# A change to a kernel

A Trainium2 kernel in Tile. Each change is traced through the code before it is run; then its result is given, and at the end why.

## The inputs

From the reference program:

~~~python
D_MODEL = 1024
BATCH = 1
SEQ = 512
DEPTH = 2
CHUNK = 64
N_MIXERS = 2
N_MAMBA = (DEPTH + 1) // 2
N_RWKV = DEPTH // 2
N_VRES = max(N_RWKV - 1, 0)
D_FF = 2816
FFN_HALF = 0.5
NORM_EPS = 1e-6
N_NORMS = 6
M_EXPAND = 2
M_D_INNER = M_EXPAND * D_MODEL
M_HEADDIM = 64
M_HEADS = M_D_INNER // M_HEADDIM
M_GROUPS = 8
M_HPG = M_HEADS // M_GROUPS
M_D_STATE = 128
M_D_CONV = 4
M_CONV_DIM = M_D_INNER + 2 * M_GROUPS * M_D_STATE
M_D_IN_PROJ = M_D_INNER + M_CONV_DIM + M_HEADS
M_DT_MIN = 0.001
M_DT_MAX = 0.1
M_NORM_EPS = 1e-5
R_HEAD = 64
R_HEADS = D_MODEL // R_HEAD
R_DECAY_LORA = 64
R_AAA_LORA = 64
R_MV_LORA = 32
R_GATE_LORA = 128
R_N_SHIFT = 6
R_LNX_EPS = 64e-5
R_L2_EPS = 1e-12
kernel_name = "hybrid_mamba2_rwkv7_macaron_sandwich"
_first_inputs = setup_inputs
_narrow_inputs = setup_inputs
~~~

The reference program's inputs, by name, type and shape:

~~~text
x: float32 [1, 512, 1024]
norms: float32 [2, 6, 1024]
ffn_w_in: float32 [2, 2, 1024, 5632]
ffn_w_out: float32 [2, 2, 2816, 1024]
m_in_proj: float32 [1, 1024, 6176]
m_conv_w: float32 [1, 4, 4096]
m_conv_b: float32 [1, 4096]
m_dt_bias: float32 [1, 32]
m_A_log: float32 [1, 32]
m_D: float32 [1, 32]
m_norm_w: float32 [1, 2048]
m_out_proj: float32 [1, 2048, 1024]
r_mix: float32 [1, 6, 1024]
r_w_rkv: float32 [1, 3, 1024, 1024]
r_w_o: float32 [1, 1024, 1024]
r_w0: float32 [1, 1024]
r_w1: float32 [1, 1024, 64]
r_w2: float32 [1, 64, 1024]
r_a0: float32 [1, 1024]
r_a1: float32 [1, 1024, 64]
r_a2: float32 [1, 64, 1024]
r_v0: float32 [0, 1024]
r_v1: float32 [0, 1024, 32]
r_v2: float32 [0, 32, 1024]
r_g1: float32 [1, 1024, 128]
r_g2: float32 [1, 128, 1024]
r_k_k: float32 [1, 1024]
r_k_a: float32 [1, 1024]
r_r_k: float32 [1, 16, 64]
r_lnx_w: float32 [1, 1024]
r_lnx_b: float32 [1, 1024]
~~~

## The kernel

This version passes the check below. Parts that the changes do not touch are left out, as marked.

~~~python
from contextlib import ExitStack
from itertools import chain
import numpy as np
import concourse.bass as bass
import concourse.bacc as bacc
import concourse.tile as tile
from concourse import mybir
from concourse.bass_utils import run_bass_kernel_spmd
F32 = mybir.dt.float32
F32R = mybir.dt.float32r
I32 = mybir.dt.int32
AF = mybir.ActivationFunctionType
# ... lines 13 to 16 left out
P = 128
T = 512
HT = 256
HALF = (slice(0, 256), slice(256, 512))
SLAB = 1024
D = 1024
KD = D // P
DFF = 2816
KF = DFF // P
EPS = 1e-6
MG = 8
MH = 32
MEPS = 1e-5
# ... lines 30 to 33 left out
V_NW = V_D + 16
V_DT = V_NW + 16
V_AL = V_DT + 1
V_MIX = V_AL + 32
# ... lines 38 to 44 left out
V_END = V_LB + 8
C_ID, C_ONE, C_TRI = 0, 128, 256
C_END = 384
R_SCAN, R_AB, R_G, R_BO, R_CM, R_SEL = 0, 512, 640, 1024, 1152, 1280
R_END = 1536
# ... lines 50 to 55 stand in the diff
        self.loaded, self.parts = [], []
        self.pos = 0
        self.lo_eng = nc.vector
        self.ahead, self.split_ahead = ahead, split_ahead
        self.limit = len(aps)
        self.hold = False
    def _load(self, upto):
        while len(self.loaded) < min(upto + 1, self.limit):
            ap = self.aps[len(self.loaded)]
            n = ap.shape[-1]
            t = self.raw.tile([P, SLAB], F32, tag="raw", name=f"raw{len(self.loaded)}")
            self.nc.sync.dma_start(t[:, :n], ap)
            self.loaded.append((t, n))
    def _split(self, upto):
        while len(self.parts) < min(upto + 1, self.limit):
            i = len(self.parts)
            self._load(i)
            t, n = self.loaded[i]
            hi = self.split.tile([P, SLAB], F32R, tag="whi", name=f"whi{i}")
            lo = self.split.tile([P, SLAB], F32R, tag="wlo", name=f"wlo{i}")
            self.nc.scalar.copy(hi[:, :n], t[:, :n])
            self.lo_eng.tensor_tensor(out=lo[:, :n], in0=t[:, :n], in1=hi[:, :n].bitcast(F32), op=ALU.subtract)
            self.parts.append((hi, lo))
    def pause_after(self, n):
        self.limit = self.pos + n
    def resume(self):
        self.limit = len(self.aps)
        self._load(self.pos + 3)
    def prefetch(self, i=None):
# ... lines 85 to 90 stand in the diff
        self.prefetch(i)
# ... lines 92 to 97 stand in the diff
        raise NotImplementedError
    def pre_x(self, hf, k):
        t, sl = self.t, HALF[hf]
        if hf == 0:
            if k == 0:
                self.x, self.sqs = [], []
                self.rs = t.slot("rs")
            self.x.append((t.slot("xh", F32R), t.slot("xl", F32R)))
        g = t.vec[:, self.gi * 8 + k: self.gi * 8 + k + 1]
        xh, xl = self.x[k]
        self.nc.scalar.mul(xh[:, sl], t.h[k][:, sl], g)
        t.stt(xl[:, sl], t.h[k][:, sl], g, xh[:, sl].bitcast(F32), ALU.mult, ALU.subtract)
    def ready(self, hf):
        self.sqs.append(self.t.squares(HALF[hf], KD))
# ... lines 112 to 118 stand in the diff
        raise NotImplementedError
class Trunk:
    def __init__(self, ctx, tc, ins, out, plan=("ffn0", "mamba", "ffn1", "ffn2", "rwkv", "ffn3")):
        nc = self.nc = tc.nc
        self.tc, self.ins = tc, ins
        self.const = ctx.enter_context(tc.tile_pool(name="const", bufs=1))
        self.small = ctx.enter_context(tc.tile_pool(name="small", bufs=4))
        self.ps = ctx.enter_context(tc.tile_pool(name="ps", bufs=8, space=PSUM))
        self.dram = ctx.enter_context(tc.tile_pool(name="dram", bufs=1, space=DRAM))
        raw = ctx.enter_context(tc.tile_pool(name="raw", bufs=4))
        split = ctx.enter_context(tc.tile_pool(name="split", bufs=8))
        self.slots = ctx.enter_context(tc.tile_pool(name="slots", bufs=56))
# ... lines 131 to 133 left out
        self.stream = Stream(nc, raw, split, [ap for s in stages for ap in s.slabs()])
        self.h = [self.slot("h") for _ in range(KD)]
        x = ins["x"].rearrange("p (k t) -> p k t", k=KD)
        self.vec = self.const.tile([P, V_END], F32, tag="vec", name="vec")
        self.cst = self.const.tile([P, C_END], F32, tag="cst", name="cst")
        nc.scalar.dma_start(self.vec, ins["vec"])
        for hf in range(2):
            for k in range(KD):
                (nc.scalar if k % 2 else nc.gpsimd).dma_start(self.h[k][:, HALF[hf]], x[:, k, HALF[hf]])
        nc.scalar.dma_start(self.cst, ins["cst"])
        self.ident = self.cst[:, C_ID:C_ID + P]
        self.ones = self.cst[:, C_ONE:C_ONE + P]
        self.tri = self.cst[:, C_TRI:C_TRI + P]
        self.new_rs()
        first = stages[0]
        for hf in range(2):
# ... lines 150 to 158 stand in the diff
        return self.slots.tile([P, T], dtype, tag="s", name=name)
    def bank(self, name):
        return self.ps.tile([P, T], F32, tag="ps", name=name)
    def mm(self, out, lhsT, rhs, start, stop=True):
        self.nc.tensor.matmul(out, lhsT, rhs, start=start, stop=stop, skip_group_check=True)
    def mm3(self, out, w, x, start, stop):
        self.mm(out, w[0], x[0], start, False)
        self.mm(out, w[0], x[1], False, False)
        self.mm(out, w[1], x[0], False, stop)
    def parts(self, t):
        hh, hl = self.slot("hh", F32R), self.slot("hl", F32R)
        self.nc.scalar.copy(hh, t)
        self.nc.vector.tensor_tensor(out=hl, in0=t, in1=hh.bitcast(F32), op=ALU.subtract)
        return hh, hl
    def tt(self, out, a, b, op, eng=None):
        (eng or self.nc.vector).tensor_tensor(out=out, in0=a, in1=b, op=op)
    def stt(self, out, a, s, b, op0, op1):
        self.nc.vector.scalar_tensor_tensor(out=out, in0=a, scalar=s, in1=b, op0=op0, op1=op1)
# ... lines 177 to 191 left out
    def row_sums(self, ssq, nb, acc=None):
        acc = self.rs_bank if acc is None else acc
        for b in range(nb):
            for j, s in enumerate(ssq):
                self.mm(acc[:, b:b + 1], s[:, b * P:(b + 1) * P], self.ones[:, 0:1],
                        start=(b == 0 and j == 0), stop=(j == len(ssq) - 1))
    def row_rstd(self, nb, mean, eps, acc=None):
        acc = self.rs_bank if acc is None else acc
        ms = self.small.tile([P, 32], F32, tag="ms", name="ms")[:, :nb]
        self.nc.vector.tensor_scalar(out=ms, in0=acc[:, :nb], scalar1=mean, scalar2=eps, op0=ALU.mult, op1=ALU.add)
        r = self.small.tile([P, 32], F32, tag="rr", name="rr")[:, :nb]
        self.rsqrt(r, ms)
        return r
    def row_spread(self, r, nb, rb=None):
        rb = self.rs_bank[:, HT:] if rb is None else rb
        for b in range(nb):
            self.mm(rb[:, b * P:(b + 1) * P], r[:, b:b + 1].broadcast_to([P, P]), self.ident, start=(b == 0))
        return rb
    def squares(self, sl, step):
        res = []
        for k in range(KD):
            s2 = self.slot("sq")[:, :HT]
            self.nc.scalar.square(s2, self.h[k][:, sl])
            if k % step:
                self.tt(res[-1], res[-1], s2, ALU.add, self.nc.gpsimd)
# ... lines 217 to 252 stand in the diff
            nc.scalar.square(sq, a)
            if mp in (1, 2):
                self.tt(sqs[hf][0], sqs[hf][0], sq, ALU.add, nc.gpsimd)
            else:
                sqs[hf].append(sq)
            z = self.slot("tg")
            for j in range(2):
                g = self.vec[:, gi * 8 + 2 * mp + j:gi * 8 + 2 * mp + j + 1]
                v = slice(j * HT, (j + 1) * HT)
                nc.vector.tensor_scalar(out=z[:, v], in0=a[:, v], scalar1=g, scalar2=None, op0=ALU.mult)
            tg[hf].append(z)
        def norm(hf):
            self.row_sums([s[:, v] for s in sqs[hf] for v in HALF], 2)
            r = self.row_rstd(2, 1.0 / D / scale ** 2, EPS / scale ** 2)
            yield
            rb = self.row_spread(r, 2)
            for z in tg[hf]:
                v = z.rearrange("p (j t) -> p j t", j=2)
                self.tt(v, v, rb.unsqueeze(1).broadcast_to([P, 2, HT]), ALU.mult)
            yield
            for k in range(KD):
                h = self.h[k][:, HALF[hf]]
                self.tt(h, h, tg[hf][k // 2][:, HALF[k % 2]], ALU.add, nc.gpsimd if k % 2 else nc.vector)
# ... lines 276 to 297 stand in the diff
            step(ha, 2)
# ... lines 299 to 312 stand in the diff
        for k in range(KD):
            for o, w, c in outs:
                self.mm3(o, [a[:, c + k * step: c + k * step + m] for a in w], [a[:, t0:t0 + n] for a in x[k]],
                         first and k == 0, k == KD - 1)
class Output(Stage):
    def __init__(self, t, out):
        self.t, self.nc = t, t.nc
        self.o = out.rearrange("p (k t) -> p k t", k=KD)
    def pre_x(self, hf, k):
        (self.nc.sync if k % 2 else self.nc.scalar).dma_start(self.o[:, k, HALF[hf]], self.t.h[k][:, HALF[hf]])
    def ready(self, hf):
        pass
# ... lines 325 to 331 stand in the diff
        f = {0: 0, 4: 1, 6: 2, 10: 3}[self.gi]
        return [self.t.ins["win"][f, j] for j in range(2 * KF)] + [self.t.ins["wout"][f, j] for j in range(KF)]
    def head(self, hf):
        t = self.t
        if hf == 0:
            self.hw = [t.stream.get() for _ in range(2 * self.HEAD)]
            self.hb, self.hid = [], {}
        banks = [t.bank("head") for _ in range(self.HEAD)]
        self.hb.append(banks)
        for k in range(KD):
            for j in range(self.HEAD):
                for i in range(2):
                    ms = slice(k * P, (k + 1) * P)
                    t.mm3(banks[j][:, HALF[i]], [a[:, ms] for a in self.hw[2 * j + i]],
                          [a[:, HALF[hf]] for a in self.x[k]], k == 0 and i == 0, k == KD - 1)
            yield
    def gate(self, j, sl, n, gu):
# ... lines 349 to 352 left out
        t.tt(g, gu[0], self.rs[:, sl], ALU.mult)
        self.nc.scalar.activation(g, g, AF.Silu)
        t.tt(u, gu[1], self.rs[:, sl], ALU.mult)
        t.tt(self.hid[j][:, sl], g, u, ALU.mult)
    def body(self, nxt):
        t = self.t
        def gates(hf):
# ... lines 360 to 374 stand in the diff
    def slabs(self):
        ins = self.t.ins
        return [ins["mdt"]] + [ins["min"][j] for j in range(48)] + [ins["mout"][j] for j in range(16)]
    def head(self, hf):
        t = self.t
        if hf == 0:
            self.hw = [t.stream.get() for _ in range(3)]
            self.dtb, self.hb = t.bank("dt"), []
        b = t.bank("head")
        self.hb.append(b)
        for k in range(KD):
            x = [a[:, HALF[hf]] for a in self.x[k]]
            t.mm3(self.dtb[:MH, HALF[hf]], [a[:, k * MH:(k + 1) * MH] for a in self.hw[0]], x,
                  k == 0 and hf == 0, k == KD - 1)
            for i in range(2):
                t.mm3(b[:, HALF[i]], [a[:, k * P:(k + 1) * P] for a in self.hw[1 + i]], x,
                      k == 0 and i == 0, k == KD - 1)
            yield
    def softplus(self, out, x, n):
        t, nc = self.t, self.nc
        sm = lambda nm: t.small.tile([P, P], F32, tag="sp_" + nm, name=nm, bufs=1)[:, :n]
        e, s, q, p = sm("e"), sm("s"), sm("q"), sm("p")
        t.stt(e, x, -1.0, x, ALU.mult, ALU.max)
        nc.scalar.activation(e, e, AF.Exp, scale=-1.0)
        nc.vector.tensor_scalar(out=s, in0=e, scalar1=2.0, scalar2=None, op0=ALU.add)
        nc.vector.reciprocal(out=s, in_=s)
        t.tt(s, s, e, ALU.mult)
        t.tt(q, s, s, ALU.mult)
        nc.vector.tensor_scalar(out=p, in0=q, scalar1=1.0 / 17, scalar2=None, op0=ALU.mult)
        for d in (15, 13, 11, 9, 7, 5, 3):
            t.stt(p, p, 1.0 / d, q, ALU.add, ALU.mult)
        t.stt(p, p, 1.0, s, ALU.add, ALU.mult)
        nc.vector.tensor_scalar(out=e, in0=x, scalar1=0.0, scalar2=None, op0=ALU.max)
        t.stt(out, p, 2.0, e, ALU.mult, ALU.add)
    def body(self, nxt):
        t, nc = self.t, self.nc
        vec, rs = t.vec, self.rs
# ... lines 412 to 451 stand in the diff
            nc.scalar.activation(a, raw, AF.Identity, scale=w(3), bias=vec[:, V_CB + ti: V_CB + ti + 1])
            for s in (1, 2, 3):
# ... lines 454 to 506 stand in the diff
                px = t.bank("xT")
                for c in range(2):
                    for q, xf in enumerate((x0, x1)):
                        nc.tensor.transpose(px[:, (2 * c + q) * P:(2 * c + q + 1) * P],
                                            xf[:, (2 * cp + c) * P:(2 * cp + c + 1) * P], t.ident)
                a, b = t.slot("xd"), t.slot("xe")
                v = lambda z: z.rearrange("p (c h d) -> p c h d", c=2, h=4)
                bc = lambda z: z[:, 2 * cp:2 * cp + 2, hs].unsqueeze(3).broadcast_to([P, 2, 4, 64])
                t.tt(v(a), v(px), bc(dt3), ALU.mult)
# ... lines 516 to 530 stand in the diff
            for c in range(3):
                pst = t.bank("dS")
                t.mm(pst[:, :256], bt[:, c * P:(c + 1) * P], xe[c // 2][:, (c % 2) * 256:(c % 2 + 1) * 256], True)
                s = t.slot("S")[:, :256]
                if c == 0:
                    nc.scalar.copy(s, pst[:, :256])
                else:
                    v = lambda z: z.rearrange("p (h d) -> p h d", h=4)
                    t.tt(v(s), v(st[-1]), eend3[:, c, hs].unsqueeze(2).broadcast_to([P, 4, 64]), ALU.mult)
                    t.tt(s, s, pst[:, :256], ALU.add)
                st.append(s)
            yield
            ys, sqs = [], []
            for q, (xf, zf) in enumerate(((x0, z0), (x1, z1))):
                py = t.bank("y")
                for c in range(4):
                    for part in range(2):
                        if part and not c:
                            continue
                        for hh in range(2):
                            hl = 2 * q + hh
# ... lines 552 to 560 stand in the diff
                s2 = t.slot("sq")
# ... lines 562 to 596 stand in the diff
        (w1, a1, g1), (w2a2, g2) = ([ins[n][j] for j in range(c)] for n, c in (("rl1", 3), ("rl2", 2)))
        return k[:6] + [w1] + k[6:] + [a1, w2a2] + r + v + [g1] + [g2] + [ins["rwo"][j] for j in range(8)]
# ... lines 599 to 605 stand in the diff
        self.r = t.row_rstd(2, 1.0 / D, EPS)
    def mix(self, i, sl, xs, ks=range(KD)):
        t, prev = self.t, None
        a, b = max(sl.start, 1), sl.stop
        def split(k, m, x):
            self.nc.scalar.copy(x[0][:, sl], m[:, sl])
            t.tt(x[1][:, sl], m[:, sl], x[0][:, sl].bitcast(F32), ALU.subtract, self.nc.vector if k % 3 == 2 else self.nc.gpsimd)
        for k in ks:
            c, u, m = i * 8 + k, self.u[k], t.slot("xm")
            if len(xs) <= k:
                xs.append((t.slot("xmh", F32R), t.slot("xml", F32R)))
# ... lines 617 to 620 left out
            t.stt(m[:, a:b], u[:, a - 1:b - 1], t.vec[:, V_MIX + c:V_MIX + c + 1], m[:, a:b], ALU.mult, ALU.add)
            if prev:
                split(*prev)
            prev = k, m, xs[k]
            yield
        split(*prev)
    def head(self, hf):
        t = self.t
        sl = HALF[hf]
        if hf == 0:
            self.hw = [t.stream.get() for _ in range(self.HEAD)]
            self.om = t.small.tile([P, 48], F32, tag="om", name="om", bufs=1)
            self.nc.vector.tensor_scalar(out=self.om, in0=t.vec[:, V_MIX:V_MIX + 48], scalar1=-1.0, scalar2=1.0,
                                         op0=ALU.mult, op1=ALU.add)
            self.u = [t.slot("u") for _ in range(KD)]
            self.xk = []
            self.pk = [t.bank("pk") for _ in range(self.HEAD)]
        rb = t.row_spread(self.r, 2, t.bank("rows")[:, :HT])
        mx = self.mix(2, sl, self.xk)
        for k in range(KD):
            t.stt(self.u[k][:, sl], t.h[k][:, sl], t.vec[:, self.gi * 8 + k: self.gi * 8 + k + 1], rb, ALU.mult, ALU.mult)
            next(mx)
            if k:
                self.keys(hf, k - 1)
            yield
        next(mx, None)
        self.keys(hf, KD - 1)
# ... lines 648 to 652 left out
    def body(self, nxt):
        t, nc = self.t, self.nc
        vec = t.vec
# ... lines 656 to 674 left out
        sm = lambda nm, n: t.small.tile([P, n], F32, tag=nm, name=nm, bufs=1)
# ... lines 676 to 681 left out
        t.stream.split_ahead = 3
        t.stream.pause_after(25)
        def col_sums(acc, j, sq, nb, first):
            for b in range(nb):
                c = 2 * (nb * j + b)
                t.mm(acc[:, c:c + 2], sq[:, b * P:(b + 1) * P], sel, first and b == 0)
        def head_rows(out, r, j, nb):
            for b in range(nb):
                for h in range(2):
                    c = 2 * (nb * j + b) + h
                    t.mm(out[h * 64:h * 64 + 64, b * P:(b + 1) * P], r[:, c:c + 1].broadcast_to([P, 64]),
                         t.ident, b == 0)
            return out
        def key_out(i, bank):
            k, sq = t.slot("k"), t.slot("sq")
            nc.scalar.copy(k, bank)
            nc.scalar.activation(sq, bank, AF.Square, scale=ps(i, V_KK))
            nc.sync.dma_start(k_d[i], k)
            return sq
        def project(x):
            o = t.bank("pj")
            t.proj([(o, t.stream.get(), 0)], x, 0, T)
            return o
        def low(out, x, first, last):
            w = t.stream.get()
            for k in range(KD):
                t.mm3(out, [a[:, k * P:(k + 1) * P] for a in w], x[k], first and k == 0, last and k == KD - 1)
# ... lines 709 to 717 stand in the diff
        for i in range(4, 8):
            o = project(self.xk)
            for j in list(sqs):
                col_sums(kacc, j, sqs.pop(j), 4, j == 0)
            step(mx, 5)
# ... lines 723 to 725 left out
        col_sums(kacc, 7, sqs.pop(7), 4, False)
        low(pw, xa, False, True)
        step(mx, 3)
        hid = t.slot("lh")
        nc.scalar.activation(hid[0:64], pw[0:64], AF.Tanh)
        nc.scalar.copy(hid[64:P], pw[64:P])
        wah = t.parts(hid)
        nc.vector.tensor_scalar(out=kss, in0=kacc[:, :64], scalar1=1e-24, scalar2=None, op0=ALU.max)
        kr_n = sm("krn", 64)
        t.rsqrt(kr_n, kss)
        step(mx, 10)
        w2a2 = t.stream.get()
# ... lines 738 to 750 left out
        st, ks = {}, {}
# ... lines 752 to 760 left out
        def decay(i):
            sg, al, e, _ = st[i]
# ... lines 763 to 766 left out
        def operands(i):
            en, al, e, rows = st.pop(i)
            k = ks.pop(i)
            ar = t.stream.split.tile([P, SLAB], F32, tag="whi", name="ars")
# ... lines 771 to 789 left out
        def finish_ops(i, pr):
            ar, bk, e = st[i]
# ... lines 792 to 801 left out
        def keep(i, pm):
            gs = t.slot("gs")
            c4 = lambda z: z.rearrange("p (c t) -> p c t", c=4)
# ... lines 805 to 815 left out
            tm = [t.stream.raw.tile([P, 32, 32], F32, tag="raw", name="tm") for _ in range(2)]
# ... lines 817 to 837 left out
        ident = t.ident
        arb, tz, sb = [], [], []
        def buffers(gq):
            z2 = [t.stream.split.tile([P, SLAB], F32, tag=tag, name="arb") if gq else
                  t.stream.raw.tile([P, SLAB], F32, tag="raw", name="arb") for tag in ("whi", "wlo")]
# ... lines 843 to 851 left out
        def load(cq, gq):
            un = units[cq, gq] = {"ar": [], "bk": []}
            for j in range(2):
                for nm, src in (("ar", ard), ("bk", bkd)):
                    z = t.slot(nm)
                    nc.sync.dma_start(z.rearrange("p (i x) -> p i x", i=2), src[cq, gq, :, 2 * j:2 * j + 2, :])
                    un[nm].append(z)
            for il in range(4):
                for h in range(2):
                    hp = slice(64 * h, 64 * h + 64)
                    nc.sync.dma_start(arb[gq][il][hp].rearrange("p (c h t) -> p c h t", c=2, h=2)[:, :, h, :],
                                      ard[cq, gq, hp, il, :].rearrange("p (c t) -> p c t", c=2))
        def inverses(cq, gq):
            tzz = tz[gq]
            r11 = units[cq, gq]["r11"] = t.slot("r11")
            for c2 in range(2):
                ha = 1 - c2
# ... lines 869 to 874 left out
        def prep(cq, gq):
            un = units[cq, gq]
            ar, bk, bd, tzz = un["ar"], un.pop("bk"), arb[gq], tz[gq]
            un["tz"] = tzz
            gs = []
            g4 = [t.stream.split.tile([P, SLAB], F32, tag="whi" if gq else "wlo", name="G") for _ in range(2)]
# ... lines 881 to 896 left out
            for c2 in range(2):
                hv, ha = slice(c2 * 64, c2 * 64 + 64), slice(64 - c2 * 64, P - c2 * 64)
# ... lines 899 to 931 left out
            bt = []
            for c2 in range(2):
                pb = t.bank("bT")
# ... lines 935 to 941 left out
            pt = t.bank("T12")
# ... lines 943 to 959 left out
        vs, pr = [], None
# ... lines 961 to 963 left out
        for n in range(2 * NP):
# ... lines 965 to 981 left out
            if n < NP:
                pr = o
# ... lines 984 to 997 left out
            if n >= 2 * NP - 2:
                if n == 2 * NP - 2:
                    first = prep(0, 0)
                step(first, 3 if n % 2 else 2)
        for _ in inv:
# ... lines 1003 to 1012 left out
        def advance(cq, gq):
# ... lines 1014 to 1018 left out
            for c2 in range(2):
                n = 2 * cq + c2
                ha, hr = slice(64 - c2 * 64, P - c2 * 64), slice(c2 * 64, c2 * 64 + 64)
# ... lines 1022 to 1031 left out
                xs = t.slot("xs")
# ... lines 1033 to 1057 left out
        xo = []
        g2 = t.stream.get()
        def finish(hf):
            sl = HALF[hf]
            acc = t.bank("vacc")
# ... lines 1063 to 1070 left out
            ms, r = (t.small.tile([P, 32], F32, tag=nm, name=nm) for nm in ("ms", "rr"))
# ... lines 1072 to 1090 left out
        for _ in first:
            pass
        fin = finish(0)
        for j in range(NP - 1):
            if j + 2 < NP:
                load(*us[j + 2])
            if j:
                inverses(*us[j + 1])
            side = prep(*us[j + 1]) if j else second
            for n in advance(*us[j]):
                step(side, n)
                if j >= 4:
                    step(fin)
        t.stream.resume()
        for _ in fin:
            pass
        for i in range(NP):
            xo.append((t.slot("xmh", F32R), t.slot("xml", F32R)))
            split(i, HALF[0])
        def last():
            yield from advance(*us[-1])
            yield from finish(1)
            for k in range(KD):
# ... lines 1114 to 1120 stand in the diff
    a["x"] = f("x")[0].T.reshape(KD, P, T).transpose(1, 0, 2).reshape(P, KD * T)
    a["win"] = f("ffn_w_in").reshape(4, KD, P, 2, KF, P).transpose(0, 4, 3, 2, 1, 5).reshape(4, 2 * KF, P, KD * P)
    a["wout"] = f("ffn_w_out").reshape(4, KF, P, D)
    w = f("m_in_proj")[0]
    a["mdt"] = w[:, 6144:].reshape(KD, P, MH).transpose(1, 0, 2).reshape(P, KD * MH)
    tiles = w[:, :6144].reshape(KD, P, 48, P).transpose(2, 1, 0, 3)
    order = []
# ... lines 1128 to 1134 stand in the diff
    a["vec"] = np.concatenate([
        f("norms").reshape(12, KD, P).transpose(2, 0, 1).reshape(P, 96),
        f("m_conv_w")[0].reshape(4, 32, P).transpose(2, 1, 0).reshape(P, 128),
        col(f("m_conv_b")[0], 32),
        col(np.repeat(f("m_D")[0], 64), 16),
        col(f("m_norm_w")[0], 16),
        dtb,
        np.repeat(f("m_A_log"), P, axis=0),
        f("r_mix")[0].reshape(6, KD, P).transpose(2, 0, 1).reshape(P, 48),
        *[col(f(n)[0].reshape(-1), 8) for n in ("r_w0", "r_a0", "r_k_k", "r_k_a", "r_r_k", "r_lnx_w", "r_lnx_b")],
    ], axis=1)
    sl = lambda v: v.reshape(KD, P, -1).transpose(1, 0, 2).reshape(P, -1)
    z = np.zeros((D, 64), np.float32)
# ... lines 1148 to 1150 left out
    a["rkrv"] = w.reshape(3, KD, P, 8, P).transpose(0, 3, 2, 1, 4).reshape(24, P, KD * P)
    a["rwo"] = f("r_w_o")[0].reshape(8, P, D)
    i, j = np.arange(P)[:, None] % 64, np.arange(P)[None, :] % 64
    one = lambda m: m.astype(np.float32)
    strict, incl, same = one(i < j), one(i <= j), np.kron(np.eye(2), np.ones((64, 64))).astype(np.float32)
# ... lines 1156 to 1164 left out
        np.eye(P, dtype=np.float32), np.ones((P, P), np.float32), np.triu(np.ones((P, P), np.float32)),
# ... lines 1166 to 1178 left out
~~~

## The check

Each version is built for the chip and then run in the instruction-level simulator with its race detector on. The run must end, and the outputs must be finite and agree with the reference within bounds. A version can fail by a data race, a semaphore race, a deadlock, NaN or inf, wrong values, a read of memory that it has not written, or a refusal by the build. The simulator fills memory that was never written with NaN and refuses most reads of bytes that still belong to an earlier tile. Tile gives a tile its slot at its first write; tiles of one tag take their slots in the order in which the code first writes them, while other ready work may be reordered; a deadlock over slots is found when the kernel is built. The race detector takes semaphore waits and drains, with what follows from them, as order. Queue order serves between TensorE's matmuls and transposes, except in the row-tile case below; on another engine it does not order a compute instruction's write after an earlier compute instruction's read, whatever the distance. It also counts as data races, when nothing orders them, two engines on one PSUM bank and 32-partition quadrant, reads included; two matmuls from different row tiles of one tiling mode into one bank and quadrant; and two Pool instructions in which different Q7 cores both read or both write the same 16 partitions, the cores being counted from each operand's start partition. A wait on an engine's compute instruction covers its earlier compute instructions. Most reads of SBUF or PSUM bytes last written under another tensor's name are refused, padding included.

## Change 1, to the kernel above

~~~diff
--- before.py
+++ after.py
@@ -50,6 +50,9 @@
 NP = 8
 DECAY = float(np.exp(-0.5))
 REPS = 64e-5
+def step(g, n=1):
+    for _ in range(n):
+        next(g, None)
 class Stream:
     def __init__(self, nc, raw, split, aps, ahead=6, split_ahead=4):
         self.nc, self.raw, self.split, self.aps = nc, raw, split, aps
@@ -85,6 +88,8 @@
         i = self.pos - 1 if i is None else i
         self._load(i if self.hold else i + self.ahead)
         self._split(i if self.hold else i + self.split_ahead)
+    def load_ahead(self, n):
+        self._load(self.pos - 1 + n)
     def get(self):
         i = self.pos
         self.pos += 1
@@ -92,6 +97,7 @@
         return self.parts[i]
 class Stage:
     TAIL = 4
+    URGENT = False
     def __init__(self, t, gi, scale):
         self.t, self.nc, self.gi, self.scale = t, t.nc, gi, scale
     def slabs(self):
@@ -112,7 +118,10 @@
     def rms_rows(self, hf):
         t = self.t
         t.row_sums(self.sqs[hf], 2)
-        self.nc.scalar.copy(self.rs[:, HALF[hf]], t.row_spread(t.row_rstd(2, 1.0 / D, EPS), 2))
+        r = t.row_rstd(2, 1.0 / D, EPS)
+        yield
+        self.nc.scalar.copy(self.rs[:, HALF[hf]], t.row_spread(r, 2))
+        yield
     def head(self, hf):
         raise NotImplementedError
     def body(self, nxt):
@@ -150,9 +159,8 @@
             for k in range(KD):
                 first.pre_x(hf, k)
             first.ready(hf)
-            for k, _ in enumerate(first.head(hf)):
-                if hf and k == KD // 2:
-                    first.rms_rows(0)
+            for _ in first.head(hf):
+                pass
         for i, st in enumerate(stages):
             st.body(stages[i + 1] if i + 1 < len(stages) else Output(self, out))
     def slot(self, name, dtype=F32):
@@ -217,36 +225,38 @@
             else:
                 res.append(s2)
         return res
-    def out_phase(self, get, nk, gi, scale, nxt, tail=0, side=None):
+    def out_phase(self, get, nk, gi, scale, nxt, side=None, wide=False):
         nc = self.nc
-        tail = tail or nxt.TAIL
-        acc = [[self.bank(f"acc{hf}{mp}") for mp in range(4)] for hf in range(1 if side else 2)]
+        mps = range(2) if wide else range(4)
+        acc = [[self.bank(f"acc{hf}{mp}") for mp in mps] for hf in range(1 if side and not wide else 2)]
+        side = side or iter(())
         def mm(hf, m, k, w, x):
             o = acc[hf][m // 2][:, (m % 2) * HT:(m % 2 + 1) * HT]
-            ms = slice(m * P, (m + 1) * P)
-            self.mm3(o, [a[:, ms] for a in w], [a[:, HALF[hf]] for a in x], k == 0 and m % 2 == 0, k == nk - 1)
-        for k in range(nk - tail):
-            w = self.stream.get()
-            x = get(k)
-            for m in range(KD):
-                for hf in range(2):
-                    mm(hf, m, k, w, x)
-        ws, xs = [], []
-        for k in range(nk - tail, nk):
-            ws.append(self.stream.get())
+            c = (k % 2 * 4 + m % 4 if wide else m) * P
+            self.mm3(o, [a[:, c:c + P] for a in w], [a[:, HALF[hf]] for a in x], k == 0 and m % 2 == 0, k == nk - 1)
+        slab = lambda k: self.stream.get() if k % 2 == 0 or not wide else ws[-1]
+        ws, xs, last = [], [], []
+        tail = nk if len(acc) == 1 else 0 if wide else nxt.TAIL
+        for k in range(nk):
+            ws.append(slab(k))
             xs.append(get(k))
-            if side:
+            if k < nk - tail:
+                for m in range(2 * len(mps)):
+                    for hf in range(2):
+                        mm(hf, m, k, ws[-1], xs[-1])
+                step(side)
+            elif len(acc) == 1:
                 for m in range(KD):
                     mm(0, m, k, ws[-1], xs[-1])
-                    next(side, None)
-        if side:
-            for _ in side:
-                pass
-            acc.append([self.bank(f"acc1{mp}") for mp in range(4)])
-        def products(hf, mp):
-            for m in (2 * mp, 2 * mp + 1):
-                for i in range(tail):
-                    mm(hf, m, nk - tail + i, ws[i], xs[i])
+                    step(side)
+        for _ in side:
+            pass
+        def products(hf, mps, outer=False):
+            for i in (mps,) if outer else ((mp,) for mp in mps):
+                ms = [m for mp in i for m in (2 * mp, 2 * mp + 1)]
+                ks = range(0 if wide else nk - tail, nk)
+                for m, k in ((m, k) for k in ks for m in ms) if outer else ((m, k) for m in ms for k in ks):
+                    mm(hf, m, k, ws[k], xs[k])
         tg, sqs = [[], []], [[], []]
         def evac(hf, mp):
             a, sq = acc[hf][mp], self.slot("sq")
@@ -276,22 +286,41 @@
                 nxt.pre_x(hf, k)
                 if k % 2:
                     yield
-            nxt.ready(hf)
-            yield
-        def step(g, n=1):
-            for _ in range(n):
-                next(g, None)
+            if nxt.URGENT:
+                nxt.ready(hf)
+            yield
         with self.tc.manual_schedule(engines=ORDERED):
-            for mp in range(4):
-                if not side:
-                    products(0, mp)
+            if wide:
+                for hf in range(2):
+                    for mp in mps:
+                        evac(hf, mp)
+                    acc[hf] += [self.bank(f"acc{hf}{mp}") for mp in (2, 3)]
+                mps, ws[:] = (2, 3), []
+                self.stream.hold = True
+                for k in range(nk):
+                    ws.append(slab(k))
+                self.stream.load_ahead(4)
+            elif len(acc) == 1:
+                acc.append([self.bank(f"acc1{mp}") for mp in range(4)])
+            for mp in mps:
+                if tail < nk:
+                    products(0, (mp,))
                 evac(0, mp)
             self.new_rs()
             na = norm(0)
-            for mp in range(4):
-                products(1, mp)
-                step(na, (1, 1, 2, 2)[mp])
-                evac(1, mp)
+            if wide:
+                step(na)
+                products(1, mps, True)
+                self.stream.hold = False
+                self.stream.prefetch()
+                step(na, 5)
+                for mp in mps:
+                    evac(1, mp)
+            else:
+                for mp in mps:
+                    products(1, (mp,))
+                    step(na, (1, 1, 2, 2)[mp])
+                    evac(1, mp)
             self.stream.hold = True
             ha, nb = nxt.head(0), norm(1)
             step(na)
@@ -299,14 +328,14 @@
             step(nb)
             step(ha, 2)
             step(nb)
-            for _ in range(4):
+            for _ in range(5):
                 step(ha)
                 step(nb)
-            step(ha)
-            step(nb)
-            for k, _ in enumerate(nxt.head(1)):
-                if k == KD // 2:
-                    nxt.rms_rows(0)
+            if not nxt.URGENT:
+                nxt.ready(0)
+                nxt.ready(1)
+            for _ in nxt.head(1):
+                pass
             self.stream.hold = False
             self.stream.prefetch()
     def proj(self, outs, x, t0, n, m=P, step=P, first=True):
@@ -325,7 +354,7 @@
     def head(self, hf):
         return iter(())
     def rms_rows(self, hf):
-        pass
+        return iter(())
 class Ffn(Stage):
     HEAD = 2
     def slabs(self):
@@ -360,15 +389,19 @@
             for j in range(self.HEAD):
                 b = self.hb[hf][j]
                 self.gate(j, HALF[hf], HT, [b[:, HALF[0]], b[:, HALF[1]]])
+        for _ in self.rms_rows(0):
+            pass
         gates(0)
+        rows = self.rms_rows(1)
         for j in range(self.HEAD, KF):
             gu = []
             for i in range(2):
                 gu.append(t.bank("gu"))
                 t.proj([(gu[i], t.stream.get(), 0)], self.x, 0, T)
-                if j == self.HEAD and i == 0:
-                    self.rms_rows(1)
-                    gates(1)
+                if j == self.HEAD:
+                    step(rows)
+                    if i:
+                        gates(1)
             self.gate(j, slice(0, T), T, gu)
         t.out_phase(lambda k: t.parts(self.hid[k]), KF, self.gi + 1, self.scale, nxt)
 class Mamba(Stage):
@@ -412,40 +445,47 @@
         sm = lambda nm: t.small.tile([P, P], F32, tag="m_" + nm, name=nm, bufs=1)
         rows_d = t.dram.tile([2, MH, T], F32, tag="mrows", name="mrows")
         yn_d = t.dram.tile([2 * MG, P, T], F32, tag="myn", name="myn")
-        self.rms_rows(1)
-        dtr = t.slot("dtr")[:MH]
-        t.tt(dtr, self.dtb[:MH], rs[:MH], ALU.mult)
+        xdt, dt, da, ea, acum, ee, eend = (sm(n) for n in ("xdt", "dt", "da", "ea", "acum", "ee", "eend"))
+        c4 = lambda z: z.rearrange("p (c h) -> p c h", c=4)
+        acum3, ee3, eend3, dt3 = c4(acum), c4(ee), c4(eend), c4(dt)
         raw0 = [t.slot("raw") for _ in range(2)]
-        for i in range(2):
-            for hf in range(2):
-                t.tt(raw0[i][:, HALF[hf]], self.hb[hf][:, HALF[i]], rs[:, HALF[hf]], ALU.mult)
-        nc.vector.tensor_scalar(out=dtr, in0=dtr, scalar1=vec[:MH, V_DT:V_DT + 1], scalar2=None, op0=ALU.add)
-        pt = t.bank("dtT")
-        for c in range(4):
-            nc.tensor.transpose(pt[:, c * MH:(c + 1) * MH], dtr[:, c * P:(c + 1) * P], t.ident[:MH, :MH])
-        xdt, dt, da, ea, acum, ee, eend = (sm(n) for n in ("xdt", "dt", "da", "ea", "acum", "ee", "eend"))
-        nc.vector.tensor_copy(xdt, pt[:, :P])
-        self.softplus(dt, xdt, P)
-        nc.scalar.activation(ea[:, :MH], vec[:, V_AL:V_AL + MH], AF.Exp)
-        c4 = lambda z: z.rearrange("p (c h) -> p c h", c=4)
-        t.stt(c4(da), c4(dt), -1.0, ea[:, :MH].unsqueeze(1).broadcast_to([P, 4, MH]), ALU.mult, ALU.mult)
-        pa = t.bank("acum")
-        t.mm(pa[:, :P], t.tri, da, True)
-        t.mm(pa[:, P:2 * P], t.ones, da, False)
-        nc.vector.tensor_copy(acum, pa[:, :P])
-        t.tt(ee, pa[:, P:2 * P], acum, ALU.subtract)
-        nc.scalar.activation(ee, ee, AF.Exp)
-        nc.scalar.activation(eend, pa[:, P:2 * P], AF.Exp)
-        pr = t.bank("acumr")
-        for c in range(4):
-            t.mm(pr[:MH, c * P:(c + 1) * P], da[:, c * MH:(c + 1) * MH], t.tri, c == 0)
-        ar = t.slot("ar")
-        nc.vector.tensor_copy(ar[:MH], pr[:MH])
-        nc.sync.dma_start(rows_d[0], ar[:MH])
-        er = t.slot("er")
-        nc.scalar.activation(er[:MH], pr[:MH], AF.Exp)
-        nc.sync.dma_start(rows_d[1], er[:MH])
-        acum3, ee3, eend3, dt3 = c4(acum), c4(ee), c4(eend), c4(dt)
+        def times():
+            for _ in self.rms_rows(0):
+                pass
+            rows = self.rms_rows(1)
+            step(rows)
+            yield
+            step(rows)
+            for i in range(2):
+                for hf in range(2):
+                    t.tt(raw0[i][:, HALF[hf]], self.hb[hf][:, HALF[i]], rs[:, HALF[hf]], ALU.mult)
+            dtr = t.slot("dtr")[:MH]
+            t.tt(dtr, self.dtb[:MH], rs[:MH], ALU.mult)
+            nc.vector.tensor_scalar(out=dtr, in0=dtr, scalar1=vec[:MH, V_DT:V_DT + 1], scalar2=None, op0=ALU.add)
+            yield
+            pt = t.bank("dtT")
+            for c in range(4):
+                nc.tensor.transpose(pt[:, c * MH:(c + 1) * MH], dtr[:, c * P:(c + 1) * P], t.ident[:MH, :MH])
+            nc.vector.tensor_copy(xdt, pt[:, :P])
+            self.softplus(dt, xdt, P)
+            nc.scalar.activation(ea[:, :MH], vec[:, V_AL:V_AL + MH], AF.Exp)
+            t.stt(c4(da), c4(dt), -1.0, ea[:, :MH].unsqueeze(1).broadcast_to([P, 4, MH]), ALU.mult, ALU.mult)
+            yield
+            pa, pr = t.bank("acum"), t.bank("acumr")
+            t.mm(pa[:, :P], t.tri, da, True)
+            t.mm(pa[:, P:2 * P], t.ones, da, False)
+            for c in range(4):
+                t.mm(pr[:MH, c * P:(c + 1) * P], da[:, c * MH:(c + 1) * MH], t.tri, c == 0)
+            ar, er = t.slot("ar"), t.slot("er")
+            nc.vector.tensor_copy(ar[:MH], pr[:MH])
+            nc.sync.dma_start(rows_d[0], ar[:MH])
+            nc.scalar.activation(er[:MH], pr[:MH], AF.Exp)
+            nc.sync.dma_start(rows_d[1], er[:MH])
+            nc.vector.tensor_copy(acum, pa[:, :P])
+            t.tt(ee, pa[:, P:2 * P], acum, ALU.subtract)
+            nc.scalar.activation(ee, ee, AF.Exp)
+            nc.scalar.activation(eend, pa[:, P:2 * P], AF.Exp)
+            yield
         def conv(raw, ti):
             a = t.slot("conv")
             w = lambda j: vec[:, V_CW + ti * 4 + j: V_CW + ti * 4 + j + 1]
@@ -454,53 +494,33 @@
                 t.stt(a[:, s:], raw[:, :T - s], w(3 - s), a[:, s:], ALU.mult, ALU.add)
             nc.scalar.activation(a, a, AF.Silu)
             return a
-        def project(g):
-            res = []
-            for s in range(3):
-                if g == 0 and s == 0:
-                    raws = raw0
-                else:
-                    raws = []
-                    for i in range(2):
-                        o = t.bank("pj")
-                        t.proj([(o, t.stream.get(), 0)], self.x, 0, T)
-                        r = t.slot("raw")
-                        t.tt(r, o, rs, ALU.mult)
-                        raws.append(r)
-                        if i == 0:
-                            yield None
-                for i, r in enumerate(raws):
-                    if s == 0:
-                        res.append(conv(r, 16 + 8 * i + g))
-                    elif s == 1:
-                        res.append(conv(r, 2 * g + i))
-                    else:
-                        nc.scalar.activation(r, r, AF.Silu)
-                        res.append(r)
-                yield None
-            yield res
+        rows, erows = {}, {}
+        def load(g):
+            rows[g], erows[g] = [], []
+            for h in range(4 * g, 4 * g + 4):
+                for i, lst in ((0, rows), (1, erows)):
+                    lst[g].append(t.slot("row"))
+                    nc.sync.dma_start(lst[g][-1], rows_d[i, h:h + 1, :].broadcast_to([P, T]))
         def ssd(g, Bf, Cf, x0, x1, z0, z1):
             heads = range(4 * g, 4 * g + 4)
             hs = slice(4 * g, 4 * g + 4)
-            rows, erows = [], []
-            for h in heads:
-                r, e = t.slot("row"), t.slot("erow")
-                nc.sync.dma_start(r, rows_d[0, h:h + 1, :].broadcast_to([P, T]))
-                nc.sync.dma_start(e, rows_d[1, h:h + 1, :].broadcast_to([P, T]))
-                rows.append(r)
-                erows.append(e)
-            pb = t.bank("BT")
+            rw, er = rows.pop(g), erows.pop(g)
+            v4 = lambda z: z.rearrange("p (c i) -> p c i", c=4)
+            pb, pcb = t.bank("BT"), t.bank("CB")
             for c in range(4):
                 nc.tensor.transpose(pb[:, c * P:(c + 1) * P], Bf[:, c * P:(c + 1) * P], t.ident)
-            bt = t.slot("bt")
-            nc.scalar.copy(bt, pb)
-            pcb = t.bank("CB")
             for c in range(4):
                 cs = slice(c * P, (c + 1) * P)
                 t.mm(pcb[:, cs], Bf[:, cs], Cf[:, cs], c == 0)
-            cb = t.slot("cb")
-            v4 = lambda z: z.rearrange("p (c i) -> p c i", c=4)
+            bt, cb = t.slot("bt"), t.slot("cb")
+            nc.scalar.copy(bt, pb)
             t.tt(v4(cb), v4(pcb), t.tri.unsqueeze(1).broadcast_to([P, 4, P]), ALU.mult)
+            for hl, h in enumerate(heads):
+                r = rw[hl]
+                for c in range(4):
+                    nc.vector.tensor_scalar(out=r[:, c * P:(c + 1) * P], in0=r[:, c * P:(c + 1) * P],
+                                            scalar1=acum3[:, c, h:h + 1], scalar2=0.0, op0=ALU.subtract, op1=ALU.min)
+                nc.scalar.activation(r, r, AF.Exp)
             yield
             xd, xe = [], []
             for cp in range(2):
@@ -516,15 +536,8 @@
                 t.tt(v(b), v(a), bc(ee3), ALU.mult, nc.gpsimd)
                 xd.append(a)
                 xe.append(b)
-            for hl, h in enumerate(heads):
-                r = rows[hl]
-                for c in range(4):
-                    nc.vector.tensor_scalar(out=r[:, c * P:(c + 1) * P], in0=r[:, c * P:(c + 1) * P],
-                                            scalar1=acum3[:, c, h:h + 1], scalar2=0.0, op0=ALU.subtract, op1=ALU.min)
-                t.tt(erows[hl], erows[hl], Cf, ALU.mult, nc.gpsimd)
-            for r in rows:
-                nc.scalar.activation(r, r, AF.Exp)
-            for r in rows:
+            for r, e in zip(rw, er):
+                t.tt(e, e, Cf, ALU.mult, nc.gpsimd)
                 t.tt(r, r, cb, ALU.mult)
             yield
             st = []
@@ -552,9 +565,9 @@
                             o = py[64 * hh:64 * hh + 64, c * P:(c + 1) * P]
                             if part == 0:
                                 t.mm(o, xd[c // 2][:, (c % 2) * 256 + hl * 64:(c % 2) * 256 + hl * 64 + 64],
-                                        rows[hl][:, c * P:(c + 1) * P], c == 0, c == 0)
+                                     rw[hl][:, c * P:(c + 1) * P], c == 0, c == 0)
                             else:
-                                t.mm(o, st[c - 1][:, hl * 64:hl * 64 + 64], erows[hl][:, c * P:(c + 1) * P], False)
+                                t.mm(o, st[c - 1][:, hl * 64:hl * 64 + 64], er[hl][:, c * P:(c + 1) * P], False)
                 y = t.slot("y")
                 t.stt(y, xf, vec[:, V_D + 2 * g + q: V_D + 2 * g + q + 1], py, ALU.mult, ALU.add)
                 t.tt(y, y, zf, ALU.mult, nc.gpsimd)
@@ -562,35 +575,56 @@
                 nc.scalar.square(s2, y)
                 ys.append(y)
                 sqs.append(s2)
-                yield
+            if g + 1 < MG:
+                load(g + 1)
             t.tt(sqs[0], sqs[0], sqs[1], ALU.add, nc.gpsimd)
             yield
             ga = t.bank("g_acc")
             t.row_sums([sqs[0]], 4, ga)
-            rb = t.row_spread(t.row_rstd(4, 1.0 / 256, MEPS, ga), 4, t.bank("g_rb"))
+            r = t.row_rstd(4, 1.0 / 256, MEPS, ga)
+            yield
+            rb = t.row_spread(r, 4, t.bank("g_rb"))
             for q in range(2):
                 nw = vec[:, V_NW + 2 * g + q: V_NW + 2 * g + q + 1]
                 t.stt(ys[q], ys[q], nw, rb, ALU.mult, ALU.mult)
                 nc.sync.dma_start(yn_d[2 * g + q], ys[q])
             yield
-        prev = None
-        for g in range(MG + 1):
-            cur = None
-            if g < MG:
-                for cur in project(g):
-                    if prev is not None:
-                        next(prev, None)
-            if prev is not None:
-                for _ in prev:
+        back, o, feats = times(), None, {0: list(raw0)}
+        for n in range(2, 6 * MG + 1):
+            g, s = divmod(n - 1, 6)
+            last, o = o, None
+            if n < 6:
+                o = t.bank("pj")
+                t.proj([(o, t.stream.get(), 0)], self.x, 0, T)
+                step(back)
+            if last is not None:
+                r = t.slot("raw")
+                t.tt(r, last, rs, ALU.mult)
+                feats[g].append(r)
+            if s == 5:
+                for i in (4, 5):
+                    nc.scalar.activation(feats[g][i], feats[g][i], AF.Silu)
+                for _ in back:
                     pass
-            prev = ssd(g, *cur) if cur is not None else None
+                if g == 0:
+                    load(0)
+                back = ssd(g, *feats.pop(g))
+                feats[g + 1] = []
+            if n >= 6:
+                step(back)
+                if n < 6 * MG:
+                    o = t.bank("pj")
+                    t.proj([(o, t.stream.get(), 0)], self.x, 0, T)
+            for i in {2: (), 3: (0, 1)}.get(n, {1: (0, 1), 3: (2, 3)}.get(s, ())):
+                feats[g][i] = conv(feats[g][i], 16 + 8 * i + g if i < 2 else 2 * g + i - 2)
         def get(k):
             y = t.slot("yn")
             nc.sync.dma_start(y, yn_d[k])
             return t.parts(y)
-        t.out_phase(get, 2 * MG, self.gi + 1, self.scale, nxt)
+        t.out_phase(get, 2 * MG, self.gi + 1, self.scale, nxt, side=back, wide=True)
 class Rwkv(Stage):
     HEAD = 4
+    URGENT = True
     def slabs(self):
         ins = self.t.ins
         k, r, v = ([ins["rkrv"][8 * m + j] for j in range(8)] for m in range(3))
@@ -599,7 +633,7 @@
     def pre_x(self, hf, k):
         pass
     def rms_rows(self, hf):
-        pass
+        return iter(())
     def ready(self, hf):
         t = self.t
         t.row_sums(t.squares(HALF[hf], 2), 2)
@@ -709,9 +743,6 @@
         xw, xa, x, xv, xg = [], [], [], [], []
         allt = slice(0, T)
         mx = chain(self.mix(1, allt, xw), self.mix(4, allt, xa), self.mix(0, allt, x))
-        def step(g, n=1):
-            for _ in range(n):
-                next(g, None)
         sqs = {i: key_out(i, self.pk[i]) for i in range(4)}
         kacc = t.bank("kacc")
         pw = t.bank("lora")
@@ -1114,7 +1145,7 @@
                 t.h[k] = t.slot("h")
                 nc.sync.dma_start(t.h[k], h_d[k])
             t.stream.split_ahead = 4
-        t.out_phase(lambda k: xo[k], KD, self.gi + 1, self.scale, nxt, tail=KD, side=last())
+        t.out_phase(lambda k: xo[k], KD, self.gi + 1, self.scale, nxt, side=last())
 def layouts(inputs):
     f = lambda n: np.asarray(inputs[n])
     a = {}
@@ -1128,7 +1159,7 @@
     for g in range(MG):
         order += [32 + g, 40 + g, 16 + 2 * g, 17 + 2 * g, 2 * g, 2 * g + 1]
     a["min"] = tiles[order].reshape(48, P, KD * P)
-    a["mout"] = f("m_out_proj")[0].reshape(16, P, D)
+    a["mout"] = f("m_out_proj")[0].reshape(8, 2, P, 2, T).transpose(3, 0, 2, 1, 4).reshape(16, P, D)
     col = lambda v, n: v.reshape(n, P).T
     dtb = np.zeros((P, 1), np.float32)
     dtb[:MH, 0] = f("m_dt_bias")[0]
~~~

### Trace

1. The hunks in order:
- `step` moves to module level.
- `load_ahead` adds a loads-only call (tag `raw`, 4 buffers).
- `URGENT` is added, and `rms_rows` becomes a generator over `rs_bank`.
- The constructor drops its early row sums.
- `out_phase` gains `wide`: two mp banks per half at a time, and 16 half-width slabs.
- The norm tail defers `ready`.
- `Ffn.body` drives `rms_rows` itself.
- Mamba's dt work becomes `times()`, its projection loop is flat, row loads move to `load(g)`, and `ssd` loses and gains yields.
- Rwkv takes the module `step` and the new call signature.
- `mout` is laid out anew.

2. Slab contents. `reshape(8, 2, P, 2, T).transpose(3, 0, 2, 1, 4)` gives slab = 8·half + pair, with columns parity·512 + t. `c = (k % 2 * 4 + m % 4) * P` reads k=0,m=0 at 0, k=7,m=3 at 896, and k=15,m=7 at 896. In the second pass `ws[:]` is emptied first, so k=0 gets slab 8 and m 4..7 maps to columns 512..1023. Values agree.

3. Stream count in Mamba. The head takes 3 slabs (mdt, min0, min1). The flat loop gets for n=2..5 (4) and n=6..47 (42), so 49 before `mout`. The wide phase takes 8+8=16, which matches `slabs()`.

4. Flat loop by hand.
- n=2: a bank is projected and `times` runs to its first yield (rs half 0 written).
- n=3: `step(back)` writes rs half 1 and raw0, and only then does `t.tt(r, last, rs)` read rs. The (0,1) convs then read raw0.
- n=4: feats[0] has length 4 and convs (2,3) run.
- n=6: s=5, index 5 is appended, `times` is drained, `load(0)` follows the writes of `rows_d`, and ssd(0) starts.
- n=8: feats[1] holds 0 and 1 and they are convolved.
- n=48: g=7, s=5, no further projection.

Conv indices `16 + 8 * i + g` and `2 * g + i - 2` equal the removed ones.

5. Does `ssd` end in time? It has six yields. Its first step comes at s=5, five more in the next trips, and the next s=5 drains it. `load(g + 1)` runs in the fourth resumption, before `rows.pop(g + 1)`. For g=7, out_phase steps at k=0..4 reach yield six, so `yn_d[14]` and `yn_d[15]` are stored long before `get(14)`. The DRAM tile carries the dependency.

6. PSUM zeroing in the wide path. The Trainium skill's PSUM page says a start clears the written-bits of the whole bank on the written quadrants, and later non-start matmuls overwrite where bits are clear.
- Phase 1, k=0: m=0 starts bank 0, m=1 overwrites its own columns, m=2 starts bank 1.
- Phase 2, half 0: m=4 runs all k, then m=5 finds clear bits.
- `outer`: m=4,5,6,7 at k=0, with starts at 4 and 6, before any k=1.

No partial sum loses its bits.

7. Bank count. Phase 1 holds 4 accumulators plus at most about 3 for ssd(7); BT and CB are released early. Phase 2's new banks are first written after the evacuation of the four old ones is emitted. At half 1 there are 2 accumulators, 1 rs bank and 4 head banks, so 7 of 8. `Ffn.body` has rs 1, hb 2 to 4 and gu 2, so 7 at most.

8. Split slots, 8 per tag. The second pass needs slabs 8..15 all live through `products(1, mps, True)`. With `hold` true, `get` splits nothing beyond index 15; the last phase 1 get had split up to 11. Exactly 8 are live. Could a look-ahead split take a slot and block? `load_ahead(4)` calls only `_load`, for 16..19, so four raw tiles fill the four buffers. The next split is in `prefetch()`, emitted after the products that free the slots.

9. That `prefetch()` emits raw 20 and 21 before the splits of 16 and 17. Those two DMAs wait on the sync queue for ACT and Vector reads. The splits need only DMAs 16 and 17, already ahead of them, and slots freed by earlier matmuls. No path leads back to DMA 20, so the wait is one-way.

10. Slots of tag `s`, 56.
- Mamba middle: h 8, x 16, rs 1, features 5, rows 8, xd/xe 4, S 3, next features about 4, so roughly 49. When `load(g + 1)` is written, the old rows have had their last read.
- Wide end of phase 1: h 8 + xs 32 = 40.
- Evacuations: tg 2 per half gives 44, sq 1 per half gives 46, with a transient one.
- After half 0 mp 2,3: tg 6, sq 3, one transient, total 50.
- `pre_x` wants 17 more only in `step(na, 5)`, after `products(1)` has released the 32.

Below 56 at every point.

11. Norm stepping. The generator yields at rstd, multiply, four times in `pre_x`, and after ready: 7. Wide steps na 1+5+1 and non-wide 6+1. nb gets 1+1+5=7. ha gets 2+2+5=9, enough for 8 yields and the tail. With `URGENT`, Rwkv's `self.r` exists at na's seventh step, before `step(ha, 2)`, and is renewed before `head(1)`. For the others `ready(0)` and `ready(1)` follow both halves of h.

12. `evac` order. tg[hf] receives mp 0,1 then 2,3. `tg[hf][k // 2]` still matches, and mp 1 and 2 find `sqs[hf][0]` present.

13. rs ownership. In `Ffn.body`, `rms_rows(0)` completes before `gates(0)`. `rows` steps twice, at i=0 and i=1, and only then come `gates(1)` and the full-width gate. `rs_bank` data survive later starts, since only bits clear, and Tile orders PE against ACT and Vector on the bank.

14. Rwkv call. len(acc)=1 gives tail=nk=8. Half 0 products run with the side, `tail < nk` is false so they are not repeated, and `products(1, ...)` spans k 0..7. The added operands are legal: Pool touches only SBUF slots, and the PSUM reads are on Vector and ACT with one PSUM input each.

15. Weighing. No fault followed from any step. The riskiest new access is holding eight split slabs at once while the stream runs ahead; it closes by `self.stream.hold = True` with `load_ahead` calling only `_load`. The remaining doubt lies in schedule-time slot pressure and the lines left out. The forecast is a pass.

Verdict before the run: it passes the check (chance of passing: 82 in 100).

### Result

The version passed the check.

## Why change 1 passed

A near version deadlocked:

~~~text
DeadlockException: Deadlock detected!
Tile whi131_7270 (needed by I-7272, InstTensorCopy from kernel.py::79) is waiting for a slot of tag 'whi' of pool 'split' (bufs=8); all of that tag's slots are held by whi123_6954, whi124_7020, whi125_7086, whi126_7152, whi127_7246, whi128_7252, whi129_7258, whi130_7264.
Tile raw135_7280 (needed by I-7281, InstDMACopy from kernel.py::70) is waiting for a slot of tag 'raw' of pool 'raw' (bufs=4); all of that tag's slots are held by raw131_7256, raw132_7262, raw133_7268, raw134_7274.
If the tiles on a line above must be live at the same time, raise bufs= for their tag or give some of them another tag.
[cut]
~~~

From that version to this one:

~~~diff
--- before.py
+++ after.py
@@ -89,4 +89,6 @@
         self._load(i if self.hold else i + self.ahead)
         self._split(i if self.hold else i + self.split_ahead)
+    def load_ahead(self, n):
+        self._load(self.pos - 1 + n)
     def get(self):
         i = self.pos
@@ -295,6 +297,8 @@
                     acc[hf] += [self.bank(f"acc{hf}{mp}") for mp in (2, 3)]
                 mps, ws[:] = (2, 3), []
+                self.stream.hold = True
                 for k in range(nk):
                     ws.append(slab(k))
+                self.stream.load_ahead(4)
             elif len(acc) == 1:
                 acc.append([self.bank(f"acc1{mp}") for mp in range(4)])
@@ -308,4 +312,6 @@
                 step(na)
                 products(1, mps, True)
+                self.stream.hold = False
+                self.stream.prefetch()
                 step(na, 5)
                 for mp in mps:
~~~

The place most easily broken is the second column pass of `wide`. `ws` keeps the last eight of the 16 `mout` slabs, whi123 to whi130, until `products(1, mps, True)`, and tag `whi` has 8 slots.

In the near version each `get` in that pass still split four ahead. The `get` of slab 127 therefore emitted the split of 131, a ninth `whi` tile, before any product of the pass. The message shows this: whi131's copy waits while 123 to 130 hold every slot.

The cycle behind it is likely this, since the message does not print it. The ScalarE copy stands before the `nc.scalar.square(sq, a)` calls of the later `evac`. `row_sums` needs those squares and stands before `products(1, ...)` on TensorE, and only those products free the slabs. raw135 waits too, because raw131 to raw134 await splits.

Here `self.stream.hold = True` makes each `get` split nothing beyond its own slab, up to 130. `self.stream.load_ahead(4)` calls only `_load`, for raw131 to raw134, exactly four buffers. `prefetch()` resumes splitting after the products.

The deciding rule, that a tile waits for a free slot of its tag and a cycle of such waits fails the build, comes from the message and the check. The near version gave no program, so nothing of it reaches a chip.

The trace in hindsight. The forecast was right. Step 8 decided it: eight live slabs, look-ahead stopped at local index 11 (whi126), no split past index 15, and only raw loads for 16 to 19. Step 9 closed the following `prefetch()`, which loads raw135 and raw136. Step 8 asked whether a look-ahead split could block but did not trace the cycle it would form. Step 10 is incomplete: its Mamba sum of 49 leaves out `bt`, which is live while `S` is built, so "Below 56 at every point" rested on a rough count. The pass settles, for the build, the slot pressure that step 15 left open. The order in which engines are held by `manual_schedule(engines=ORDERED)` rests on a left-out line.

To carry over. When a change keeps a whole pass of streamed tiles live until late products, count the live tiles plus the stream's look-ahead against `bufs` for each tag. Check also that, where `manual_schedule` pins the engine's order and the count exceeds `bufs`, look-ahead splits are emitted only after the products that free the slots.
